# A change to a kernel

A Trainium2 kernel in Tile. Each change is traced through the code before it is run; then its result is given, and at the end why.

## The inputs

From the reference program:

~~~python
D_MODEL = 1024
BATCH = 1
SEQ = 512
DEPTH = 1
N_MEM = 256
GRID_W = 64
HY_W = 512
NA_HEADS = 8
NA_HEAD_DIM = 64
NA_W = NA_HEADS * NA_HEAD_DIM
NA_WIN_ROWS = 8
NA_WIN_COLS = 16
SC_W = 512
XA_HEADS = 4
XA_HEAD_DIM = D_MODEL // XA_HEADS
D_FF = 2816
HY_ORDER = 2
HY_EMB = 33
HY_HIDDEN = 64
HY_FAST_DECAY = 0.3
HY_SLOW_DECAY = 1.5
HY_TARGET = 1e-2
N_BRANCH = 3
EPS = 1e-6
PROJ_W = 3 * HY_W + 3 * NA_W + 3 * SC_W + N_BRANCH * D_MODEL
kernel_name = "hybrid_hyena_natten_shortconv_encoder"
_drawn_inputs = setup_inputs
def setup_inputs(seed: int = 0) -> dict:
    key = jax.random.key(seed)
    ks = jax.random.split(key, 24)
    def nrm(k, shape, scale):
        return jax.random.normal(k, shape, jnp.float32) * scale
    return {
        "x": nrm(ks[0], (BATCH, SEQ, D_MODEL), 1.0),
        "mem": nrm(ks[1], (BATCH, N_MEM, D_MODEL), 1.0),
        "norm_gains": 1.0 + nrm(ks[2], (DEPTH, 6, D_MODEL), 0.05),
        "mem_norm": 1.0 + nrm(ks[3], (DEPTH, D_MODEL), 0.05),
        "w_in": nrm(ks[4], (DEPTH, D_MODEL, PROJ_W), D_MODEL ** -0.5),
        "gate_bias": nrm(ks[5], (DEPTH, N_BRANCH, D_MODEL), 0.02),
        "hy_short_w": nrm(ks[6], (DEPTH, 3, 3 * HY_W), 3 ** -0.5),
        "hy_w1": nrm(ks[7], (DEPTH, HY_EMB, HY_HIDDEN), HY_EMB ** -0.5),
        "hy_b1": nrm(ks[8], (DEPTH, HY_HIDDEN), 0.02),
        "hy_w2": nrm(ks[9], (DEPTH, HY_HIDDEN, HY_HIDDEN), HY_HIDDEN ** -0.5),
        "hy_b2": nrm(ks[10], (DEPTH, HY_HIDDEN), 0.02),
        "hy_w3": nrm(ks[11], (DEPTH, HY_HIDDEN, 2 * HY_ORDER * HY_W), 0.05 * HY_HIDDEN ** -0.5),
        "hy_freq": 1.0 + nrm(ks[12], (DEPTH, 2, HY_HIDDEN), 0.05),
        "hy_bias": nrm(ks[13], (DEPTH, HY_ORDER, HY_W), 0.1),
        "na_rpb": nrm(ks[14], (DEPTH, NA_HEADS, 2 * NA_WIN_ROWS - 1, 2 * NA_WIN_COLS - 1), 0.02),
        "sc_conv_w": nrm(ks[15], (DEPTH, 3, SC_W), 3 ** -0.5),
        "w_branch": nrm(ks[16], (DEPTH, N_BRANCH, HY_W, D_MODEL), HY_W ** -0.5),
        "w_out": nrm(ks[17], (DEPTH, D_MODEL, D_MODEL), D_MODEL ** -0.5),
        "xa_wq": nrm(ks[18], (DEPTH, D_MODEL, D_MODEL), D_MODEL ** -0.5),
        "xa_wkv": nrm(ks[19], (DEPTH, D_MODEL, 2 * D_MODEL), D_MODEL ** -0.5),
        "xa_wo": nrm(ks[20], (DEPTH, D_MODEL, D_MODEL), D_MODEL ** -0.5),
        "ffn_up": nrm(ks[21], (DEPTH, D_MODEL, 2 * D_FF), D_MODEL ** -0.5),
        "ffn_conv": nrm(ks[22], (DEPTH, 3, 2 * D_FF), 3 ** -0.5),
        "ffn_down": nrm(ks[23], (DEPTH, D_FF, D_MODEL), D_FF ** -0.5),
    }
def setup_inputs(seed=0):
    import zlib
    import numpy as np
    out = dict(_drawn_inputs(seed))
    spreads = {}
    factors = {'gate_bias': 8.0, 'hy_b1': 8.0, 'hy_b2': 8.0, 'hy_freq': 8.0, 'na_rpb': 26.761}
    for name, (base, spread) in spreads.items():
        noise = np.random.default_rng([zlib.crc32(name.encode()), seed]).standard_normal(out[name].shape)
        drawn = base * np.exp(spread * noise) if base else spread * noise
        out[name] = __import__('jax').numpy.asarray(drawn.astype(out[name].dtype))
    for name, factor in factors.items():
        out[name] = (out[name] * factor).astype(out[name].dtype)
    return out
~~~

## The kernel

This version passes the check below. Parts that the changes do not touch are left out, as marked.

~~~python
from contextlib import ExitStack
from itertools import islice
import concourse.bass as bass
from concourse import mybir
F32 = mybir.dt.float32
F32R = mybir.dt.float32r
ACT = mybir.ActivationFunctionType
ALU = mybir.AluOpType
AX = mybir.AxisListType
PSUM = bass.MemoryType.PSUM
P = 128
L = 512
D = 1024
M = 256
KD = D // P
CH = 512
# ... lines 17 to 20 left out
GM = 0
GB = GM + 8
HYW = GB + 24
# ... lines 24 to 26 left out
def f(ap):
    return ap.bitcast(F32)
# ... lines 29 to 35 left out
class Trunk:
    def __init__(self, ctx, tc, d, dump=None):
# ... lines 38 to 40 left out
        self.base = ctx.enter_context(tc.tile_pool(name="base", bufs=1))
        self.dram = ctx.enter_context(tc.tile_pool(name="scratch", bufs=1, space=bass.MemoryType.DRAM))
        self.psum = ctx.enter_context(tc.tile_pool(name="psum", bufs=1, space=PSUM))
    def pool(self, name, **kw):
        return self.tc.tile_pool(name=name, bufs=1, reuse_waits="tile", **kw)
    def mm_bank(self):
        return self.psum.tile([P, 512], F32, tag="mm", bufs=4, name="mm")
    def aux_bank(self):
        return self.psum.tile([P, 512], F32, tag="aux", bufs=4, name="aux")
    def tmp(self, tag, shape=(P, 512), bufs=2, dtype=F32):
        return self.little.tile(list(shape), dtype, tag=tag, bufs=bufs, name=tag)
    def high(self, out, in_, scale=1.0):
        self.nc.scalar.activation(out=out, in_=in_, func=ACT.Copy, bias=0.0, scale=scale)
    def low(self, out, in_, high, eng=None):
        (eng or self.nc.vector).tensor_tensor(out=out, in0=in_, in1=f(high), op=ALU.subtract)
    def split(self, out_h, out_l, in_, eng=None):
        self.high(out_h, in_)
        self.low(out_l, in_, out_h, eng)
    def mm3(self, out, a, b, first, last):
        (ah, al), (bh, bl) = a, b
        mm = self.nc.tensor.matmul
        mm(out, ah, bh, start=first, stop=False)
        mm(out, ah, bl, start=False, stop=False)
        mm(out, al, bh, start=False, stop=last)
    def block(self, src):
        h = self.base.tile([P, 1024], F32R, tag="wh", bufs=4, name="wh")
        lo = self.base.tile([P, 1024], F32R, tag="wl", bufs=4, name="wl")
        self.load_split(h[:], lo[:], src)
        return h, lo
    def block_parts(self, src):
        raw, h, lo = (self.base.tile([P, 1024], t, tag=tag, bufs=n, name=tag) for tag, t, n in
# ... lines 72 to 76 left out
    def load_raw(self, src):
        raw = self.base.tile([P, 1024], F32, tag="wr", bufs=3, name="wr")
        self.nc.sync.dma_start(out=raw[:], in_=src)
        return raw
    def load_split(self, h, lo, src, eng=None):
        self.split(h, lo, self.load_raw(src)[:], eng)
    def colvec(self, c):
        return self.cols[:, c : c + 1]
    WARM = 10
    def first_constants(self):
        nc, b = self.nc, self.little
        self.ones = b.tile([P, P], F32, name="ones")
        nc.vector.memset(self.ones[:], 1.0)
        ps = self.aux_bank()
        for i in range(self.WARM):
            nc.tensor.matmul(ps[:, :P], self.ones[:], self.ones[:], start=i == 0, stop=i == self.WARM - 1)
        self.gain0 = b.tile([P, KD], F32, name="gain0")
        nc.sync.dma_start(out=self.gain0[:], in_=self.d["gain0"])
    def constants(self):
        nc, b, d = self.nc, self.little, self.d
        self.cols = b.tile([P, NCOL], F32, name="cols")
        nc.sync.dma_start(out=self.cols[:], in_=d["cols"])
        self.ident = b.tile([P, P], F32, name="ident")
        nc.sync.dma_start(out=self.ident[:], in_=d["ident"])
        self.eps = b.tile([P, 33], F32, name="eps")
        nc.vector.memset(self.eps[:, 0:1], EPS)
# ... lines 103 to 113 left out
    def token_squares(self, tot, n):
        ps = self.aux_bank()
        nt, last = n // P, len(tot) - 1
        for j in range(nt):
            for i, t in enumerate(tot):
                self.nc.tensor.matmul(ps[:, j : j + 1], t[:, j * P : (j + 1) * P], self.ones[:, 0:1],
                                      start=j == i == 0, stop=j == nt - 1 and i == last)
        return ps
    def token_rstd(self, pool, ssq, n):
        nc = self.nc
        nt = n // P
        r = self.rstd(ssq[:, :nt], nt)
        bc = self.aux_bank()
        dg = pool.tile([P, nt, P], F32, name="diag")
        nc.vector.tensor_tensor(out=dg[:], in0=shaped(self.ident[:], 0, [0, nt], [1, P]), in1=shaped(r, 0, [1, nt], [0, P]),
                                op=ALU.mult)
        nc.tensor.matmul(bc[:, :n], self.ones[:], dg[:].rearrange("p a b -> p (a b)"), start=True, stop=True)
        return bc, r
    def load_feature(self, pool, src, n, k):
        raw = pool.tile([P, n], F32, tag="nc_raw", bufs=KD, name="nc_raw")
        self.nc.sync.dma_start(out=raw[:], in_=src[:, k, :])
        return raw
    def squares(self, pool, raw, n, tot, square, add):
        sq = pool.tile([P, n], F32, tag="nc_sq", bufs=4, name="nc_sq")
        if square is self.nc.scalar:
            square.activation(out=sq[:], in_=raw[:], func=ACT.Square)
        else:
            square.tensor_tensor(out=sq[:], in0=raw[:], in1=raw[:], op=ALU.mult)
        if tot is not None:
            add.tensor_tensor(out=sq[:], in0=sq[:], in1=tot[:], op=ALU.add)
        return sq
    def normed(self, pool, keep, raw, bc, n, gcol, name):
        t = pool.tile([P, n], F32, tag="nc_sq", bufs=4, name="nc_t")
        self.nc.vector.scalar_tensor_tensor(out=t[:], in0=raw[:], scalar=self.colvec(gcol), in1=bc, op0=ALU.mult, op1=ALU.mult)
        h = keep.tile([P, n], F32R, tag=name + "h", bufs=KD, name=name + "h")
        lo = keep.tile([P, n], F32R, tag=name + "l", bufs=KD, name=name + "l")
        self.split(h[:], lo[:], t[:])
        return h, lo
    def norm_columns(self, pool, src, n, gcol, name, keep, out):
        raws, tot = [], None
        for k in range(KD):
# ... lines 155 to 202 stand in the diff
        for k in range(KD):
            c = slice(k * P, (k + 1) * P)
# ... lines 205 to 215 stand in the diff
        nc.scalar.activation(out=out, in_=ps, func=ACT.Copy, bias=0.0, scale=self.colvec(w1))
        nc.vector.scalar_tensor_tensor(
# ... lines 218 to 225 stand in the diff
            )
    def sine(self, pool, ps, rows, bcol, fcol):
        nc, v = self.nc, self.nc.vector
        a, t, n = (pool.tile([P, CH], F32, tag=tag, bufs=b, name=tag)[:rows, :] for tag, b in (("hfa", 2), ("hfb", 2), ("dec", 2)))
        sm = self.small
        v.tensor_scalar(out=a, in0=ps, scalar1=sm[:rows, bcol : bcol + 1], scalar2=sm[:rows, fcol : fcol + 1],
                        op0=ALU.add, op1=ALU.mult)
        magic = 12582912.0
        v.tensor_scalar(out=t, in0=a, scalar1=0.15915494309189535, scalar2=magic, op0=ALU.mult, op1=ALU.add)
        v.tensor_scalar(out=n, in0=t, scalar1=-magic, scalar2=None, op0=ALU.add)
        for c in (6.28125, 0.0019353071795864769):
            v.scalar_tensor_tensor(out=a, in0=n, scalar=-c, in1=a, op0=ALU.mult, op1=ALU.add)
# ... lines 238 to 260 stand in the diff
        self.low(hs[64:, :], h2[64:, :], hs[64:, :])
        yield hs
    def filter_mats(self, pool):
        nc, d = self.nc, self.d
        mats = {}
        for n in ("cos", "sin"):
            h, lo = (pool.tile([P, 1024], F32R, name=n + s) for s in "hl")
            for c in self.HALVES:
                raw = pool.tile([P, CH], F32, tag="kt", bufs=4, name="raw")
                nc.sync.dma_start(out=raw[:], in_=d["hy_" + n][:, c])
                self.split(h[:, c], lo[:, c], raw[:], nc.gpsimd)
            mats[n] = tuple(q[:].rearrange("p (a b) -> p a b", a=4) for q in (h, lo))
        self.kd = self.dram.tile([2, 2, P, 8, 256], F32, name="kd")
# ... lines 274 to 290 stand in the diff
            nc.sync.dma_start(out=dec[:], in_=d["decay"][:, t, :])
            part = []
            for i, n in enumerate("ab"):
                ps = self.aux_bank()
                c = slice(i * CH, (i + 1) * CH)
                tt = slice(t * P, (t + 1) * P)
                nc.tensor.matmul(ps[:], hs[:, tt], w3a[:, c], start=True, stop=False)
                nc.tensor.matmul(ps[:], hs[:, tt], w3b[:, c], start=False, stop=True)
                e = pool.tile([P, CH], F32, tag="hf" + n, bufs=2, name="hf")
                nc.vector.tensor_tensor(out=e[:], in0=ps[:], in1=dec[:], op=ALU.mult)
                part.append(e)
            if not t:
                s = part[0][0:1, :]
                nc.vector.tensor_tensor(out=s, in0=s, in1=part[1][0:1, :], op=ALU.add)
                nc.vector.scalar_tensor_tensor(out=s, in0=s, scalar=0.5, in1=bias[:], op0=ALU.mult, op1=ALU.add)
            for n, s in zip("ab", part):
                h = pool.tile([P, CH], F32R, tag="h" + n, bufs=4, name="h" + n)
                lo = pool.tile([P, CH], F32R, tag="l" + n, bufs=4, name="l" + n)
                self.split(h[:], lo[:], s[:])
                ab[n, t] = (h[:], lo[:])
        yield ab
    PLACES = ((0, 1), (6, 3), (4, 5), (2, 7))
    def spectra(self, pool, mats, ab, o):
        nc = self.nc
        half = slice(0, P), slice(P, 2 * P)
        for ri, (n, m) in enumerate((("a", "cos"), ("b", "sin"))):
            def product(tiles, fs):
                ps = self.aux_bank()
                for t in tiles:
                    self.mm3(ps[:], tuple(q[:, t, fs] for q in mats[m]), ab[n, t], t == tiles[0], t == tiles[-1])
                return ps
            four, two = product((0,), half[0]), product((1,), half[0])
            odd = [product((2, 3), half[ft]) for ft in range(2)]
            plus, minus = (pool.tile([P, CH], F32, tag="od", bufs=2, name="od") for _ in range(2))
            self.high(minus[:], two[:])
            nc.vector.tensor_tensor(out=plus[:], in0=four[:], in1=minus[:], op=ALU.add)
            nc.vector.tensor_tensor(out=minus[:], in0=four[:], in1=minus[:], op=ALU.subtract)
            for ft, ev in enumerate((plus, minus)):
                for side in range(2):
                    k = pool.tile([P, CH], F32, tag="kt", bufs=4, name="kt")
                    if not ri:
                        nc.vector.tensor_tensor(out=k[:], in0=ev[:], in1=odd[ft][:], op=ALU.subtract if side else ALU.add)
                    elif not side:
                        nc.vector.scalar_tensor_tensor(out=k[:], in0=odd[ft][:], scalar=-1.0, in1=ev[:], op0=ALU.mult, op1=ALU.subtract)
                    else:
                        nc.vector.tensor_tensor(out=k[:], in0=odd[ft][:], in1=ev[:], op=ALU.subtract)
                    nc.sync.dma_start(out=self.kd[o, :, :, self.PLACES[2 * side + ft][ri], :].rearrange("c p x -> p c x"),
                                      in_=k[:].rearrange("p (a b) -> p a b", a=2))
            yield
    def hyena_consts(self, pool):
        nc, d = self.nc, self.d
        self.waves = {}
        raws = [pool.tile([P, 2048], F32, tag="ab", bufs=2, name="raw") for _ in range(2)]
        for i, n in enumerate(("f", "e", "o")):
            raw = raws[i % 2][:, i // 2 * 1024 : (i // 2 + 1) * 1024]
            nc.sync.dma_start(out=raw, in_=d["hy_" + n])
# ... lines 347 to 356 stand in the diff
        sh, sl = (pool.tile([P, 4, 256], F32R, tag="s" + q, bufs=1, name="s" + q) for q in "hl")
        for i in range(2):
            tr = self.aux_bank()
            for r in range(4):
                nc.tensor.transpose(tr[:, r * P : (r + 1) * P], shaped(v[i][:], r, [4, P]), self.ident[:])
            cs = slice(i * P, (i + 1) * P)
            t3 = tr[:].rearrange("p (a b) -> p a b", a=4)
            self.split(sh[:, :, cs], sl[:, :, cs], t3)
        return sh, sl
    def conv_forward(self, pool, c, o, folded):
        nc, v = self.nc, self.nc.vector
        sh, sl = folded
        k = pool.tile([P, 8, 256], F32, tag="kst", bufs=1, name="kst")
        for i in range(2):
            nc.sync.dma_start(out=k[:, 4 * i : 4 * i + 4], in_=self.kd[o, c, :, 4 * i : 4 * i + 4])
        wh, wl = self.waves["f"]
        def sums(r):
            ps = self.aux_bank()
            for cs in range(2):
                w = slice((2 * r + cs) * P, (2 * r + cs + 1) * P)
                self.mm3(ps[:, cs * 256 : (cs + 1) * 256], (wh[:, w], wl[:, w]), (sh[:, r, :], sl[:, r, :]), cs == 0, cs == 1)
            return ps
        even, odd, plus = (pool.tile([P, 1024], F32, tag="fly" + q, bufs=1, name="fly") for q in "eop")
        for out, r in ((even, 0), (odd, 1)):
            low, high = out[:, 0:512], out[:, 512:1024]
# ... lines 382 to 384 left out
            if r:
                high = shaped(out[:], 768, [-256, 2], [1, 256])
# ... lines 387 to 394 left out
        a, b = (pool.tile([P, 2048], F32, tag="ab", bufs=2, name="ab") for _ in range(2))
# ... lines 396 to 402 left out
        for t, op, eng in ((a, ALU.add, v), (b, ALU.subtract, nc.gpsimd)):
            def part(i, step):
                return shaped(t[:], 256 * i, [256 * step, 2], [1, 256])
            eng.tensor_tensor(out=part(0, 4), in0=part(0, 4), in1=part(1, 4), op=op)
            eng.tensor_tensor(out=part(6, -4), in0=part(6, -4), in1=part(3, 4), op=op)
            eng.tensor_tensor(out=part(1, 2), in0=part(0, 6), in1=part(4, -2), op=ALU.add)
            eng.tensor_tensor(out=part(5, 2), in0=part(0, 6), in1=part(4, -2), op=ALU.subtract)
        return a, b
    def conv_split(self, pool, y):
        out = []
        for t, q in zip(y, "cs"):
            h, lo = (self.products.tile([P, 4, 256], F32R, tag="y" + q + s, bufs=1, name="y" + q + s) for s in "hl")
            self.split(h[:], lo[:], shaped(t[:], 256, [512, 4], [1, 256]))
            out.append((h, lo))
        return out
    def conv_back(self, y, gate):
        nc = self.nc
        for i in range(2):
            uw = self.aux_bank()
            for n, q in enumerate("eo"):
                for m in range(4):
                    ft, cs = m // 2, m % 2
                    part, c = 2 * n + ft, slice(i * P, (i + 1) * P)
                    fs = slice(m * 256, (m + 1) * 256)
                    self.mm3(uw[:, n * 256 : (n + 1) * 256], tuple(t[:, part, c] for t in y[cs]), tuple(t[:, fs] for t in self.waves[q]),
                             n == 0 and m == 0, n == 1 and m == 3)
            g = shaped(gate[i][:], 0, [1, 2], [2, 256])
# ... lines 430 to 483 stand in the diff
            if step >= 2:
                h, bp = (step - 2) // 2, step % 2
                if step % 4 == 2:
                    po = self.aux_bank()
                self.na_values(h, bp, turned.pop(step - 2), v, po)
                if step % 4 == 1:
                    hi, lo = (yp.tile([P, L], F32R, tag="yb" + q, bufs=4, name="yb" + q) for q in "hl")
                    src = shaped(po[:], 7 * 16 + 15, [128, 4], [-16, 8], [-1, 16])
                    nat = [[16, 4], [64, 8], [1, 16]]
                    self.high(shaped(hi[:], 0, *nat), src)
                    self.low(shaped(lo[:], 0, *nat), src, shaped(hi[:], 0, *nat))
                    out.append((hi[:], lo[:]))
            if 1 <= step < 17:
                turned[step - 1] = self.na_turn(pool, weights.pop(step - 1), step % 2)
            next(between, None)
# ... lines 499 to 506 stand in the diff
            qa = pool.tile([P, L], F32R, tag="qa", bufs=4, name="qa")
            src = shaped(pq[own, :], 7 * 64 + 15, [16, 4], [-64, 8], [-1, 16])
            self.high(qa[own, :].rearrange("p (b r c) -> p b r c", b=4, r=8), src)
            self.low(qa[oth, :].rearrange("p (b r c) -> p b r c", b=4, r=8), src,
                     qa[own, :].rearrange("p (b r c) -> p b r c", b=4, r=8))
            ka = pool.tile([P, L], F32R, tag="ka", bufs=4, name="ka")
            kb = pool.tile([P, L], F32R, tag="kb", bufs=3, name="kb")
            self.high(ka[own, :], pk[own, :])
            self.low(ka[oth, :], pk[own, :], ka[own, :])
            nc.sync.dma_start(out=f(kb[oth, :]), in_=f(ka[own, :]))
            nc.sync.dma_start(out=f(kb[own, :]), in_=f(ka[oth, :]))
            out.append([qa, ka, kb, None])
        return out
    def na_weights(self, pool, h, bp, head, mask):
        nc, d = self.nc, self.d
        qa, ka, kb, gm = head
        if gm is None:
            g = pool.tile([P, 8, 48], F32, tag="rpb", bufs=1, name="rpb")
            src = bass.AP(d["na_rpb"].tensor, d["na_rpb"].offset + h * 16 * 720, [[48, 8], [720, 16], [1, 384]])
            nc.sync.dma_start(out=g[:].rearrange("p r x -> p (r x)"), in_=src)
            gm = head[3] = []
            for i, x0 in enumerate((16, 8, 0)):
                t = pool.tile([P, 8, 32], F32, tag="gm", bufs=4, name="gm")
                nc.gpsimd.tensor_tensor(out=t[:], in0=g[:, :, x0 : x0 + 32], in1=shaped(mask[:], 32 * i, [0, 8], [1, 32]),
                                        op=ALU.add)
                gm.append(t)
        ps = self.aux_bank()
# ... lines 534 to 554 left out
        pt = pool.tile([P, 512], F32, tag="npt", bufs=2, name="npt")
# ... lines 556 to 567 left out
    def softmax(self, pool, out, s, scale):
        nc = self.nc
        nm, sm, rs = (self.tmp("smx" + q, (P, 2), bufs=4) for q in "msr")
        nc.vector.tensor_reduce(out=nm[:], in_=s[:], axis=AX.X, op=ALU.max, negate=True)
        if scale != 1.0:
            nc.vector.tensor_scalar(out=nm[:], in0=nm[:], scalar1=scale, scalar2=None, op0=ALU.mult)
        for i in range(2):
            nc.scalar.activation(out=out[:, i, :], in_=s[:, i, :], func=ACT.Exp, bias=nm[:, i : i + 1], scale=scale,
                                 accum_out=sm[:, i : i + 1])
        nc.vector.reciprocal(out=rs[:], in_=sm[:])
        for i in range(2):
            nc.vector.tensor_scalar(out=out[:, i, :], in0=out[:, i, :], scalar1=rs[:, i : i + 1], scalar2=1.0,
                                    op0=ALU.mult, op1=ALU.mult)
    def split_tiles(self, pool, name, ys):
        out = []
        for y in ys:
            h, lo = (pool.tile([P, L], F32R, tag=name + q, bufs=4, name=name + q) for q in "hl")
            self.split(h[:], lo[:], y[:])
            out.append((h[:], lo[:]))
# ... lines 587 to 594 stand in the diff
        for k in range(4):
            c = slice(i * 512 + k * P, i * 512 + (k + 1) * P)
            self.mm3(ps[:], (w[0][:, c], w[1][:, c]), y[k], k == 0, k == 3)
        return ps
    BESIDE = 14
    def merge_first(self, pool, dp, x, ya, yc, out):
        nc = self.nc
        gs, gb = [], []
        out.append((gs, gb))
        for i in range(2):
            gs.append(self.gate(pool, 0, 2 * dp + i, x, "gsum", 4))
            yield
        w = self.block(self.d["w_branch"][dp, 0])
# ... lines 608 to 610 left out
        yield
        gc = []
        for i in range(2):
            gc.append(self.gate(pool, 2, 2 * dp + i, x, "gtmp", 2))
            yield
        w = self.block(self.d["w_branch"][dp, 2])
        for i in range(2):
            ps = self.branch(w, i, yc)
            nc.vector.tensor_tensor(out=gc[i][:], in0=ps[:], in1=gc[i][:], op=ALU.mult)
            nc.gpsimd.tensor_tensor(out=gs[i][:], in0=gs[i][:], in1=gc[i][:], op=ALU.add)
# ... lines 621 to 637 left out
    def token_product(self, wres, src, lhs, gain, gain2, ht, between=()):
# ... lines 639 to 648 left out
        late = []
        for j in range(4):
            js = slice(j * P, (j + 1) * P)
            banks = []
# ... lines 653 to 671 left out
    def rstd_sqrt(self, ssq, rest=None):
        nc, v = self.nc, self.nc.vector
        bias = self.eps[:, 0:1]
        if rest is not None:
            e = self.tmp("rste", (P, 1), bufs=4)
            v.tensor_scalar(out=e[:], in0=rest, scalar1=1.0 / D, scalar2=EPS, op0=ALU.mult, op1=ALU.add)
            bias = e[:]
# ... lines 679 to 688 left out
    HALVES = (slice(0, 512), slice(512, 1024))
# ... lines 690 to 710 left out
        h, lo = (t[:, j // 2] for t in ht)
# ... lines 712 to 737 left out
    def memory_values(self, vm, mem, n):
        banks = [self.mm_bank() for _ in range(2)]
        for kp in range(4):
# ... lines 741 to 752 left out
        ps = self.mm_bank()
        self.project_all(ps, w, ht)
        h, lo = (pool.tile([P, L], F32R, tag="qo" + s, bufs=10, name="xq") for s in "hl")
# ... lines 756 to 826 left out
    LATE = 6
    def mlp_down(self, yp, act):
# ... lines 829 to 832 left out
        for n in range(2):
            banks = [self.mm_bank() for _ in range(4)]
            ws = []
# ... lines 836 to 839 left out
            late = self.LATE if n else 0
            for kp in range(KF // 2):
                ws.append(self.block(d["ffn_down"][n, kp]))
                for k in (2 * kp, 2 * kp + 1):
                    if k < KF - late:
                        for j in range(4):
                            one(j, k)
            for j in range(4):
                for k in range(KF - late, KF):
                    one(j, k)
                junk = yp.tile([P, 512], F32, tag="y1", bufs=2, name="y1")
                self.square_sum(acc[j][:, n : n + 1], banks[j][:], junk[:])
                nc.vector.tensor_tensor(out=ys[n][j][:], in0=banks[j][:], in1=gain[:, n * 512 : (n + 1) * 512], op=ALU.mult)
# ... lines 853 to 855 left out
                x = self.xr[j]
                rows = slice(j * P, (j + 1) * P)
                for i, c in enumerate(self.HALVES):
                    nc.vector.scalar_tensor_tensor(out=x[:, c], in0=ys[i][j][:], scalar=r[:, 0:1], in1=x[:, c],
                                                   op0=ALU.mult, op1=ALU.add)
                    nc.sync.dma_start(out=d["out"][rows, c], in_=x[:, c])
    def go(self):
        tc, nc, d = self.tc, self.nc, self.d
        right, left = ExitStack(), ExitStack()
        def on_right(name):
# ... lines 866 to 915 stand in the diff
        fill = beside()
        with self.pool("products") as self.products, self.pool("spectral") as sp:
            self.hyena_consts(sp)
            parts = ((0, 0), (0, 1), (1, 0), (1, 1))
            last = None
            for n, (o, c) in enumerate(parts):
                next(fill)
                y = self.conv_forward(sp, c, o, folded)
                next(fill)
                if last:
                    self.conv_back(*last)
                next(fill)
                if n < 3:
                    o2, c2 = parts[n + 1]
                    folded = self.conv_in(hy, vx[4 * o2 + 2 * c2 : 4 * o2 + 2 * c2 + 2])
                last = self.conv_split(sp, y), vx[4 * o + 4 + 2 * c : 4 * o + 6 + 2 * c]
            next(fill)
            next(fill)
            self.conv_back(*last)
            for _ in fill:
                pass
        yp = on_right("y")
        ya = self.split_tiles(yp, "ya", vx[8:])
        yc = self.split_tiles(yp, "yc", yc)
        left.close()
        gp = on_right("gates")
        with self.pool("natten") as na:
            first = []
# ... lines 944 to 947 left out
        for n, _ in enumerate(gates, self.BESIDE + 1):
# ... lines 949 to 1011 left out
def host(a):
# ... lines 1013 to 1025 left out
    w_in = a["w_in"][0]
# ... lines 1027 to 1056 left out
    dec = np.exp((-t * deltas).astype(np.float64)).astype(f32)[order]
# ... lines 1058 to 1079 left out
    at = np.arange(32)[None, :]
    mask = []
    for b, base in ((0, 0), (1, 8), (3, 32)):
        first = np.clip(16 * b + back - 8, 0, 48) - base
# ... lines 1084 to 1100 left out
~~~

## The check

Each version is built for the chip and then run in the instruction-level simulator with its race detector on. The run must end, and the outputs must be finite and agree with the reference within bounds. A version can fail by a data race, a semaphore race, a deadlock, NaN or inf, wrong values, a read of memory that it has not written, or a refusal by the build. The simulator fills memory that was never written with NaN and refuses most reads of bytes that still belong to an earlier tile. Tile gives a tile its slot at its first write; tiles of one tag take their slots in the order in which the code first writes them, while other ready work may be reordered; a deadlock over slots is found when the kernel is built.

## Change 1, to the kernel above

~~~diff
--- before.py
+++ after.py
@@ -155,48 +155,79 @@
             raws.append(self.load_feature(pool, src, n, k))
             tot = self.squares(pool, raws[k], n, tot, self.nc.scalar, self.nc.vector)
         yield
-        bc, _ = self.token_rstd(pool, self.token_squares([tot], n), n)
+        bc, _ = self.token_rstd(pool, self.token_squares([tot[:]], n), n)
         out += zip(*[self.normed(pool, keep, raws[k], bc[:, :n], n, gcol + k, name) for k in range(KD)])
         yield
-    def open_input(self, pool, keep, ahead):
-        nc = self.nc
-        xh, xl, blocks, raws = [], [], [], []
+    def open_input(self, pn, pf, keep, ahead, small):
+        nc = self.nc
+        eh, el, raws = [], [], []
+        def feature():
+            k = len(raws)
+            raws.append(self.load_feature(pn, self.d["xt"], L, k))
+            g = self.gain0[:, k : k + 1]
+            h = pf.tile([P, L], F32R, tag="h" + "ab"[k // 4], bufs=4, name="eh")
+            lo = pf.tile([P, L], F32R, tag="l" + "ab"[k // 4], bufs=4, name="el")
+            self.high(h[:], raws[k][:], g)
+            nc.vector.scalar_tensor_tensor(out=lo[:], in0=raws[k][:], scalar=g, in1=f(h[:]), op0=ALU.mult, op1=ALU.subtract)
+            eh.append(h)
+            el.append(lo)
+        banks = [self.mm_bank() for _ in range(4)]
+        ws = []
+        def part(b, ks):
+            h, lo = ws[b]
+            for k in ks:
+                c = slice(k * P, (k + 1) * P)
+                self.mm3(banks[b][:], (h[:, c], lo[:, c]), (eh[k][:], el[k][:]), k == 0, k == KD - 1)
         first = self.block_parts(ahead[0])
+        feature()
+        ws.append(next(first))
+        feature()
+        next(first)
+        feature()
+        ws.append(self.block(ahead[1]))
+        feature()
+        ws.append(self.block(ahead[2]))
+        for k in range(4, KD):
+            feature()
+        small()
+        self.constants()
+        ws.append(self.block(ahead[3]))
+        part(0, range(4))
+        part(1, range(4))
+        part(2, range(4))
+        sine = self.filter_net(pf, self.hy)
+        next(sine)
+        for k in range(4, KD):
+            for b in range(3):
+                part(b, (k,))
+        wide = [pf.tile([P, 1024], F32, tag="w3" + n, bufs=1, name="sq") for n in "ab"]
+        sq = [pn.tile([P, L], F32, tag="nc_sq", bufs=4, name="nc_sq")[:] for _ in range(4)] + [t[:, c] for t in wide for c in self.HALVES]
         for k in range(KD):
-            if k < 2:
-                blocks = [next(first)]
-            if k in (2, 5):
-                blocks.append(self.block(ahead[len(blocks)]))
-            raws.append(self.load_feature(pool, self.d["xt"], L, k))
-            if k == 1:
-                self.constants()
-            g = self.gain0[:, k : k + 1]
+            nc.scalar.activation(out=sq[k], in_=raws[k][:], func=ACT.Square)
+        next(sine)
+        ssq = self.token_squares(sq, L)
+        part(3, range(4))
+        bc, r = self.token_rstd(pn, ssq, L)
+        part(3, range(4, KD))
+        self.token_scale = pf.tile([P, P], F32, name="token_scale")
+        nc.vector.tensor_copy(out=self.token_scale[:, 0:4], in_=r)
+        scale = pf.tile([P, L], F32, name="scale")
+        self.high(scale[:], bc[:])
+        def scaled(b):
+            t = self.tap() if b == 3 else pf.tile([P, L], F32, tag="scaled", bufs=3, name="scaled")
+            nc.vector.tensor_tensor(out=t[:], in0=banks[b][:], in1=scale[:], op=ALU.mult)
+            return t
+        def norm(k):
+            t = pn.tile([P, L], F32, tag="nc_sq", bufs=4, name="nc_t")
+            nc.vector.scalar_tensor_tensor(out=t[:], in0=raws[k][:], scalar=self.gain0[:, k : k + 1], in1=scale[:],
+                                           op0=ALU.mult, op1=ALU.mult)
             h = keep.tile([P, L], F32R, tag="xh", bufs=KD, name="xh")
             lo = keep.tile([P, L], F32R, tag="xl", bufs=KD, name="xl")
-            self.high(h[:], raws[k][:], g)
-            nc.vector.scalar_tensor_tensor(out=lo[:], in0=raws[k][:], scalar=g, in1=f(h[:]), op0=ALU.mult, op1=ALU.subtract)
-            xh.append(h)
-            xl.append(lo)
-        tot = []
-        for k in range(KD):
-            late = k >= 4
-            sq = self.squares(pool, raws[k], L, tot.pop() if k % 4 else None, nc.scalar if k % 2 else nc.vector,
-                              nc.vector if late else nc.gpsimd)
-            tot.append(sq)
-        banks = [self.project(w, (xh, xl)) for w in blocks[:2]]
-        ssq = self.token_squares(tot, L)
-        banks.append(self.project(blocks[2], (xh, xl)))
-        bc, r = self.token_rstd(pool, ssq, L)
-        self.token_scale = keep.tile([P, P], F32, name="token_scale")
-        nc.vector.tensor_copy(out=self.token_scale[:, 0:4], in_=r)
-        self.scale = keep.tile([P, L], F32, name="scale")
-        self.high(self.scale[:], bc[:])
-        self.keep = keep
-        return (xh, xl), banks
-    def scaled(self, ps):
-        t = self.keep.tile([P, L], F32, tag="scaled", bufs=2, name="scaled")
-        self.nc.vector.tensor_tensor(out=t[:], in0=ps[:], in1=self.scale[:], op=ALU.mult)
-        return t
+            self.split(h[:], lo[:], t[:])
+            return h, lo
+        return (eh, el), scaled, norm, sine
+    def tap(self):
+        return self.ht.tile([P, L], F32, tag="tap", bufs=1, name="tap")
     def project(self, src, x, n=L):
         h, lo = self.block(src) if isinstance(src, bass.AP) else src
         ps = self.mm_bank()
@@ -205,11 +236,12 @@
             self.mm3(ps[:, :n], (h[:, c], lo[:, c]), (x[0][k][:], x[1][k][:]), k == 0, k == KD - 1)
         return ps
     def projections(self, srcs, x):
-        ws = [self.block(src) for src in srcs[:2]]
-        for i in range(len(srcs)):
-            if i + 2 < len(srcs):
-                ws.append(self.block(srcs[i + 2]))
-            yield self.project(ws[i], x)
+        srcs = iter(srcs)
+        ws = [self.block(src) for src in islice(srcs, 2)]
+        yield
+        while ws:
+            ws += [self.block(src) for src in islice(srcs, 1)]
+            yield self.project(ws.pop(0), x)
     def conv3(self, out, ps, col, spare=False):
         nc = self.nc
         w0, w1, w2 = col
@@ -218,8 +250,9 @@
             out=out[:, 1:L], in0=ps[:, 0 : L - 1], scalar=self.colvec(w0), in1=out[:, 1:L], op0=ALU.mult, op1=ALU.add
         )
         if spare:
-            self.high(ps[:, 1:L], ps[:, 1:L], self.colvec(w2))
-            nc.gpsimd.tensor_tensor(out=out[:, 0 : L - 1], in0=out[:, 0 : L - 1], in1=ps[:, 1:L], op=ALU.add)
+            t = self.tap()
+            self.high(t[:, 1:L], ps[:, 1:L], self.colvec(w2))
+            nc.gpsimd.tensor_tensor(out=out[:, 0 : L - 1], in0=out[:, 0 : L - 1], in1=t[:, 1:L], op=ALU.add)
         else:
             nc.vector.scalar_tensor_tensor(
                 out=out[:, 0 : L - 1], in0=ps[:, 1:L], scalar=self.colvec(w2), in1=out[:, 0 : L - 1], op0=ALU.mult, op1=ALU.add
@@ -238,23 +271,24 @@
         v.tensor_scalar(out=t, in0=a, scalar1=PI, scalar2=-PI, op0=ALU.min, op1=ALU.max)
         nc.scalar.activation(out=n, in_=t, func=ACT.Sin)
         return n
+    def filter_small(self, pool):
+        d = self.d
+        self.small = pool.tile([P, 64], F32, name="hysmall")
+        self.z = pool.tile([P, CH], F32, tag="dec", bufs=2, name="z")
+        self.w12 = pool.tile([33, 64], F32, name="w1"), pool.tile([64, P], F32, name="w2")
+        for out, n in ((self.small[:, 0:4], "small"), (self.w12[0][:], "w1"), (self.w12[1][:], "w2")):
+            self.nc.sync.dma_start(out=out, in_=d["hy_" + n])
+        self.nc.sync.dma_start(out=self.z[:33, :], in_=d["z"])
     def filter_net(self, pool, keep):
-        nc, d = self.nc, self.d
-        sm = pool.tile([P, 64], F32, name="hysmall")
-        nc.sync.dma_start(out=sm[:, 0:4], in_=d["hy_small"])
-        self.small = sm
-        z = pool.tile([P, CH], F32, tag="dec", bufs=2, name="z")
-        nc.sync.dma_start(out=z[:33, :], in_=d["z"])
-        w1 = pool.tile([33, 64], F32, name="w1")
-        nc.sync.dma_start(out=w1[:], in_=d["hy_w1"])
-        w2 = pool.tile([64, P], F32, name="w2")
-        nc.sync.dma_start(out=w2[:], in_=d["hy_w2"])
+        nc = self.nc
+        w1, w2 = self.w12
         ps = self.aux_bank()
-        nc.tensor.matmul(ps[:64, :], w1[:], z[:33, :], start=True, stop=True)
+        nc.tensor.matmul(ps[:64, :], w1[:], self.z[:33, :], start=True, stop=True)
         h1 = self.sine(pool, ps[:64, :], 64, 0, 1)
         yield
         ps = self.aux_bank()
         nc.tensor.matmul(ps[:], w2[:], h1, start=True, stop=True)
+        yield
         h2 = self.sine(pool, ps[:], P, 2, 3)
         hs = keep.tile([P, L], F32, tag="vx2", bufs=4, name="h2s")[:].bitcast(F32R)
         self.high(hs, h2)
@@ -274,17 +308,15 @@
         return mats
     def filter_taps(self, pool, hs, o):
         nc, d = self.nc, self.d
-        bias = self.mats.tile([1, CH], F32, tag="od", bufs=2, name="hybias")
-        nc.sync.dma_start(out=bias[:], in_=d["hy_bias"][:, o, :])
-        w3a = pool.tile([P, 1024], F32R, name="w3a")
-        w3b = pool.tile([P, 1024], F32R, name="w3b")
+        w3a, w3b = (pool.tile([P, 1024], F32R, tag="w3" + n, bufs=1, name="w3" + n) for n in "ab")
         raw = self.load_raw(d["hy_w3"][o])
         w3 = pool.tile([P, 1024], F32, tag="w3", bufs=1, name="w3")
         for i, op in enumerate((ALU.add, ALU.subtract)):
             nc.gpsimd.tensor_tensor(out=w3[:, i * CH : (i + 1) * CH], in0=raw[:, 0:CH], in1=raw[:, CH:], op=op)
-        self.split(w3a[:64, :], w3b[:64, :], w3[:64, :], nc.gpsimd)
-        self.split(w3b[64:, :], w3a[64:, :], w3[64:, :], nc.gpsimd)
+        self.split(w3a[:], w3b[:], w3[:], nc.gpsimd)
         yield
+        bias = self.mats.tile([1, CH], F32, tag="od", bufs=2, name="hybias")
+        nc.sync.dma_start(out=bias[:], in_=d["hy_bias"][:, o, :])
         ab = {}
         for t in range(4):
             dec = pool.tile([P, CH], F32, tag="dec", bufs=2, name="dec")
@@ -347,10 +379,9 @@
             h, lo = (pool.tile([P, 1024], F32R, name="wave" + n + q) for q in "hl")
             self.split(h[:], lo[:], raw, nc.gpsimd if i else None)
             self.waves[n] = (h, lo)
-    def hyena_project(self, pool, blk, ps):
-        got = self.scaled(ps)
+    def hyena_project(self, pool, blk, got):
         t = pool.tile([P, L], F32, tag="vx%d" % (blk // 4), bufs=4, name="vx")
-        self.conv3(t[:], got[:], [HYW + tap * 12 + blk for tap in range(3)], blk not in (0, 1, 4))
+        self.conv3(t[:], got[:], [HYW + tap * 12 + blk for tap in range(3)], blk not in (0, 1, 4, 5))
         return t
     def conv_in(self, pool, v):
         nc = self.nc
@@ -430,54 +461,54 @@
             nc.vector.tensor_tensor(out=g, in0=uw[:].rearrange("p (a b) -> p a b", a=2), in1=g, op=ALU.mult)
     def short_conv(self, pool, banks, i, out):
         nc = self.nc
-        cg = self.scaled(next(banks))
+        cg = pool.tile([P, L], F32, tag="scg", bufs=1, name="scg")
+        self.high(cg[:], next(banks)[:])
         yield
-        px = self.scaled(next(banks))
         cx = pool.tile([P, L], F32, tag="scx", bufs=1, name="scx")
-        nc.gpsimd.tensor_tensor(out=cx[:], in0=px[:], in1=cg[:], op=ALU.mult)
+        nc.vector.tensor_tensor(out=cx[:], in0=next(banks)[:], in1=cg[:], op=ALU.mult)
         t = pool.tile([P, L], F32, tag="sct", bufs=1, name="sct")
         self.conv3(t[:], cx[:], [SCW + tap * 4 + i for tap in range(3)])
         yield
-        pb = self.scaled(next(banks))
         y = pool.tile([P, L], F32, tag="yc", bufs=4, name="yc")
-        nc.gpsimd.tensor_tensor(out=y[:], in0=pb[:], in1=t[:], op=ALU.mult)
+        nc.vector.tensor_tensor(out=y[:], in0=next(banks)[:], in1=t[:], op=ALU.mult)
         out.append(y)
         yield
     BASES = (0, 8, 24, 32)
-    def values(self, pool, x):
+    def values(self, pool, x, ws):
         nc = self.nc
         banks = [self.mm_bank() for _ in range(4)]
         for kp in range(4):
-            h, lo = self.block(self.d["w_v"][0, kp])
+            h, lo = ws[kp]
             for kk in range(2):
                 k = 2 * kp + kk
                 c = slice(kk * 512, (kk + 1) * 512)
                 for j in range(4):
                     js = slice(j * P, (j + 1) * P)
                     self.mm3(banks[j][:], tuple(x[s][k][:, js] for s in range(2)), (h[:, c], lo[:, c]), k == 0, k == KD - 1)
-        vd = self.dram.tile([8, 64, CH], F32, name="vd")
+        self.vd = self.dram.tile([8, 64, CH], F32, name="vd")
         for j in range(4):
-            t = pool.tile([P, CH], F32, tag="npt", bufs=2, name="vraw")
+            t = pool.tile([P, CH], F32, tag="scaled", bufs=3, name="vraw")
             self.high(t[:], banks[j][:], self.token_scale[:, j : j + 1])
-            nc.sync.dma_start(out=vd[2 * j : 2 * j + 2], in_=t[:])
+            nc.sync.dma_start(out=self.vd[2 * j : 2 * j + 2], in_=t[:])
+    def value_tiles(self, pool):
         v = {}
         for b in range(4):
             for j in range(2):
                 t = pool.tile([P, CH], F32, tag="v", bufs=8, name="v")
-                nc.sync.dma_start(out=t[:], in_=vd[4 * j : 4 * j + 4, self.BASES[b] : self.BASES[b] + 32, :])
+                self.nc.sync.dma_start(out=t[:], in_=self.vd[4 * j : 4 * j + 4, self.BASES[b] : self.BASES[b] + 32, :])
                 v[b, j] = t
         return v
     def natten(self, pool, yp, x, between):
         nc, d = self.nc, self.d
         mask = pool.tile([P, 4, 32], F32, name="mask")
         nc.sync.dma_start(out=mask[:, 0:3], in_=d["na_mask"])
-        out, heads, weights, turned, v = [], {}, {}, {}, None
+        v = self.value_tiles(pool)
+        out, heads, weights, turned = [], {}, {}, {}
         for step in range(18):
             h, bp = step // 2, step % 2
             if step < 16:
                 if not step:
                     heads[0], heads[1] = self.na_project(pool, 0, x)
-                    v = self.values(pool, x)
                 if step % 4 == 2 and step < 12:
                     heads[h + 1], heads[h + 2] = self.na_project(pool, step // 4 + 1, x)
                 weights[step] = self.na_weights(pool, h, bp, heads[h], mask)
@@ -499,8 +530,8 @@
         return out
     def na_project(self, pool, hp, x):
         nc, d = self.nc, self.d
-        pq = self.scaled(self.project(d["w_in"][12 + hp], x))
-        pk = self.scaled(self.project(d["w_in"][16 + hp], x))
+        pq = self.project(d["w_in"][12 + hp], x)
+        pk = self.project(d["w_in"][16 + hp], x)
         out = []
         for e in range(2):
             own, oth = slice(64 * e, 64 * e + 64), slice(64 - 64 * e, 128 - 64 * e)
@@ -587,8 +618,8 @@
         return out
     def gate(self, pool, b, dt, x, tag, bufs):
         g = pool.tile([P, L], F32, tag=tag, bufs=bufs, name=tag)
-        self.nc.vector.tensor_tensor(out=g[:], in0=self.project(self.d["w_in"][36 + 8 * b + dt], x)[:], in1=self.scale[:], op=ALU.mult)
-        self.nc.scalar.activation(out=g[:], in_=g[:], func=ACT.Sigmoid, bias=self.colvec(GB + 8 * b + dt), scale=1.0)
+        ps = self.project(self.d["w_in"][36 + 8 * b + dt], x)
+        self.nc.scalar.activation(out=g[:], in_=ps[:], func=ACT.Sigmoid, bias=self.colvec(GB + 8 * b + dt), scale=1.0)
         return g
     def branch(self, w, i, y):
         ps = self.mm_bank()
@@ -866,50 +897,62 @@
             return right.enter_context(self.pool(name, side="right"))
         def on_left(name):
             return left.enter_context(self.pool(name))
-        hp = on_right("ht")
-        hy = on_left("hyena")
+        hp = self.ht = on_right("ht")
+        hy = self.hy = on_left("hyena")
         w_in = d["w_in"]
         vx = [None] * 12
-        with self.pool("norm1") as pn:
-            self.first_constants()
-            mine = [0, 1, 4, 5, 8, 9]
-            x, early = self.open_input(pn, hp, [w_in[i] for i in mine])
-        early = dict(zip(mine, early))
-        def columns(*blocks):
-            for i in blocks:
-                vx[i] = self.hyena_project(hy, i, early[i] if i in early else self.project(w_in[i], x))
-        with self.pool("mats") as self.mats, self.pool("filters") as pf:
-            net = self.filter_net(pf, hy)
-            next(net)
-            columns(0, 1)
-            hs = next(net)
-            columns(4, 5)
-            mats = self.filter_mats(self.mats)
-            taps = self.filter_taps(pf, hs, 0)
-            next(taps)
-            columns(8)
-            ab = next(taps)
-            columns(9)
-            sp = self.spectra(self.mats, mats, ab, 0)
-            next(sp)
-            columns(2)
-            next(sp)
-            folded = self.conv_in(hy, [vx[0], vx[1]])
-            taps = self.filter_taps(pf, hs, 1)
-            next(taps)
-            ab = next(taps)
-            columns(3)
-            sp = self.spectra(self.mats, mats, ab, 1)
-            next(sp)
-            columns(6)
-            next(sp)
-        columns(7)
+        early = (0, 1, 4, 5)
+        def column(i, ps):
+            vx[i] = self.hyena_project(hy, i, ps)
+        with self.pool("filters", side="right") as pf:
+            with self.pool("norm1") as pn:
+                self.first_constants()
+                raw, scaled, norm, sine = self.open_input(pn, pf, hp, [w_in[i] for i in early], lambda: self.filter_small(pf))
+                got = [scaled(b) for b in range(3)]
+                wv = [self.block(d["w_v"][0, 0])]
+                got.append(scaled(3))
+                hs = next(sine)
+                taps = self.filter_taps(pf, hs, 0)
+                wv.append(self.block(d["w_v"][0, 1]))
+                x = [norm(k) for k in range(4)]
+                wv.append(self.block(d["w_v"][0, 2]))
+                x += [norm(k) for k in range(4, KD)]
+                x = tuple(zip(*x))
+                next(taps)
+                wv.append(self.block(d["w_v"][0, 3]))
+            for i, ps in zip(early, got):
+                column(i, ps)
+            self.values(pf, raw, wv)
+            hyena = (8, 9, 2, 3, 6, 7, 10, 11)
+            banks = self.projections([w_in[i] for i in hyena + (28, 32, 24, 29, 33, 25, 30, 34, 26, 31, 35, 27)], x)
+            blocks = iter(hyena)
+            def columns():
+                column(next(blocks), next(banks))
+            with self.pool("mats") as self.mats:
+                next(banks)
+                mats = self.filter_mats(self.mats)
+                ab = next(taps)
+                columns()
+                sp = self.spectra(self.mats, mats, ab, 0)
+                next(sp)
+                columns()
+                next(sp)
+                folded = self.conv_in(hy, [vx[0], vx[1]])
+                taps = self.filter_taps(pf, hs, 1)
+                next(taps)
+                columns()
+                ab = next(taps)
+                columns()
+                sp = self.spectra(self.mats, mats, ab, 1)
+                next(sp)
+                columns()
+                next(sp)
+        columns()
         yc = []
         sc = on_left("short")
         def beside():
-            banks = self.projections([w_in[i] for i in (10, 11, 28, 32, 24, 29, 33, 25, 30, 34, 26, 31, 35, 27)], x)
             for i in (10, 11):
-                vx[i] = self.hyena_project(hy, i, next(banks))
+                columns()
                 yield
             for i in range(4):
                 yield from self.short_conv(sc, banks, i, yc)
~~~

### Trace

1. Hunks in order.
 - `norm_columns`: passes `[tot[:]]`.
 - `open_input`: `eh`/`el` under tags `ha`,`hb`,`la`,`lb` (pool `pf`), four mm banks, squares in `nc_sq` and `w3a`/`w3b`, `scale`, `scaled`, `norm`, `tap`.
 - `projections`: primed generator. `conv3`: spare path goes through `tap`.
 - `filter_small`/`filter_net`: loads moved out, one more yield. `filter_taps`: whole-tile split, `bias` moved after the yield.
 - `hyena_project`, `short_conv`, `na_project`, `gate`: read projection banks directly.
 - `values` takes ready blocks; `value_tiles` is separate.
 - `go`: pools reordered, `filters` on the right.

2. Squares. `sq` has 4 tiles `nc_sq` plus 2x2 halves of `wide`, 8 = KD. `token_squares` runs j=0..3 with i=0..7; start is only at j=i=0 and stop at j=3, i=7. Does column 1, lacking start, add to stale data? The Trainium skill (PSUM) says the first start clears the bits of the whole bank over the written quadrants, and a later matmul overwrites where the bit is clear. Each column is overwritten once and then accumulated. Closed.

3. Accumulation in `banks`. `part(0..2, range(4))` then k=4..7 per bank, then `part(3, ...)`. Each bank gets start at k=0 and stop at k=7 in its own 2 KiB bank, so interleaving clears nobody's bits. `ws[0]` is the first `next(first)`; the second `next(first)` comes before any `part`. The yield lines are left out, but the old code rebound to the later yield of the same `h, lo` tiles. Order of ws appends: 0, 1, 2, 3, matching early (0,1,4,5).

4. Weight slots. `wh` has 4: ws[0..3]. `wv[0]` is fifth and needs ws[0], whose last read is `part(0,(7,))`, already written. `wv[3]` needs ws[3], last read in `part(3, range(4, KD))`, also earlier. At `values` four wv blocks are live, and only afterwards does `next(banks)` load two. In the steady state `ws +=` one makes three live. No hoarded fifth block.

5. `pf` tags. `ha` has 4 slots: eh[0..3]; `hb`: eh[4..7]. `filter_taps` reuses `ha`..`lb` in its second part, run by `ab = next(taps)`. Would that wait on a tile still to be read? The last readers of eh/el are in `self.values(pf, raw, wv)`, which precedes it. The first `next(taps)` touches only `w3a`,`w3b`,`w3`; `wide` was last read by `token_squares` earlier. Closed.

6. `dec` (2 slots): z, h1, then h2 needing z free (read by the first matmul), then dec t=0 needing h1 free (read by the w2 matmul), t=1 needing h2 free (read into `hs` before). `hfa`/`hfb` advance likewise. Generator: first next gives h1, second issues the w2 matmul, third gives `hs`; `go` makes that third call. Aux banks: warm-up, z product, w2 product, ssq, then bc as fifth takes the warm-up bank, which has no reader left. No cycle.

7. Does the new `w3a`/`w3b` layout alter the product? `hs` holds high in rows 0-63 and low in 64-127. Old sums: hi·Wh+lo·Wl and hi·Wl+lo·Wh. New: hi·Wh+lo·Wh and hi·Wl+lo·Wl. Total is the same, given the doubled rows the old form also needed.

8. `scaled` (3 slots): b=0,1,2; `got[3]` goes to `tap` (1 slot). Early blocks 0,1,4,5 are exactly the non-spare ones, so none calls `tap()` while `got[3]` is pending. `column(5, ...)` reads it before block 8 writes `tap`. `values` then takes `scaled` for vraw after all early columns were read. In the spare path columns 1..511 of `tap` are written and those are read; column 0 is not read.

9. Scaling. Later projections use x from `norm`: raw·gain·scale, then split; dropping `scaled` there is equivalent. `values` uses unscaled `raw` and multiplies rows by `token_scale`. Early columns multiply by `scale`. Each path is scaled exactly once.

10. Engine legality. GpSimd in `conv3` now reads `tap`, SBUF. In `short_conv` the products moved to Vector with one PSUM and one SBUF input; `cg` is copied to SBUF first. `low` in `na_project` has `src` in PSUM and `qa` in SBUF. `gate` reads PSUM on Scalar. The PSUM page permits these and limits Vector to one PSUM tensor input.

11. Column counts. `next(banks)` primes with None before any `columns()`. Calls: 8,9,2,3,6 in `mats`, 7 after, 10,11 in `beside`: 8. Four `short_conv` take 12 more: 20 sources, 20 uses. Order 28,32,24 matches cg, x, b. `conv_in` for vx[0], vx[1] follows their columns; vx[2], vx[3] exist before spectral. `vx2` has 4 slots: hs, 8, 9, 10, then 11 needs hs, last read in the second taps. Closed. `beside` still yields 2+12=14 times.

12. Pool lifetime. Right: ht, filters; left: hyena, norm1, then mats. norm1 closes before mats opens, mats before filters, then `short`: each side is last-in first-out. `self.mats` is used by `bias` only after the yield, when mats is open. `token_scale` and `scale` live in pf and are last read in `values`/`norm`. `vd` is in DRAM, written by DMA and read later through the same tile, so Tile orders it.

13. Space with filters and mats open, bytes: weight tags in base 45056; ht 32768+2048=34816; hyena 24576+8192=32768; filters: 32768 (ha..lb)+12288 (hfa,hfb,dec)+12288 (w3*)+1024 (small,w1,w2)+512+2048+6144=67072; mats 16384+8192+4096=28672. Sum 208384 against about 212992, leaving 4608 for `little` and unseen tiles. `little` shows ones 512, ident 512, gain0 32, eps about 160, the columns table and small temporaries. Is that enough? The old spectral phase was: base 45056, ht 39424, hyena 32768, short 12288, products 16384, spectral 24576+16384+8192+12288=61440, total 207360, with the same `little`. The new total is 1024 above a total that fitted; the new spectral phase is 204800. NCOL is left out, so the last kilobyte cannot be shown, but a table of a few hundred columns fits.

14. Missing names: `self.scale`, `self.keep` are gone; every printed user is changed. `self.ht`, `self.hy` are set before `open_input` and `conv3` use them. Users in left-out lines cannot be judged.

15. Weighing: no printed step fails. The riskiest new access is the reuse of `tap` and of `ha`..`lb`; it is closed by `column(i, ps)` and `self.values(pf, raw, wv)` standing before the reusing calls. Residual risk is the space total and unseen lines. The forecast is a pass.

Verdict before the run: it passes the check (chance of passing: 82 in 100).

### Result

The version passed the check. It also gave the right result on a Trainium2 chip.

## Why change 1 passed

A near version deadlocked:

~~~text
DeadlockException: Deadlock detected!
Tile tap_479 (needed by I-480, InstActivation from kernel.py::53) is waiting for a slot of tag 'tap' (without tag= or offset=, a tile's tag is its name) of pool 'ht' (bufs=1); all of that tag's slots are held by tap_373.
Tile wh_1230 (needed by I-1234, InstActivation from kernel.py::53) is waiting for a slot of tag 'wh' (without tag= or offset=, a tile's tag is its name) of pool 'base' (bufs=4); all of that tag's slots are held by wh_1013, wh_1089, wh_1167, wh_892.
[cut]
~~~

From that version to this one:

~~~diff
--- before.py
+++ after.py
@@ -382,5 +382,5 @@
     def hyena_project(self, pool, blk, got):
         t = pool.tile([P, L], F32, tag="vx%d" % (blk // 4), bufs=4, name="vx")
-        self.conv3(t[:], got[:], [HYW + tap * 12 + blk for tap in range(3)], blk not in (0, 1, 4))
+        self.conv3(t[:], got[:], [HYW + tap * 12 + blk for tap in range(3)], blk not in (0, 1, 4, 5))
         return t
     def conv_in(self, pool, v):
~~~

`open_input` puts the fourth early product in the only `tap` slot: `t = self.tap() if b == 3 else ...`. That tile is `got[3]`, the input of block 5, and its last reads are in block 5's own `conv3`. With `spare` true, `conv3` would call `t = self.tap()` and run `self.high(t[:, 1:L], ps[:, 1:L], self.colvec(w2))`, where `ps` is the old `tap` tile. The new tile needs the slot before this activation can write, and the slot is freed only after the activation has read: a cycle inside one instruction.

The tuple `(0, 1, 4, 5)` in `hyena_project` sends block 5 down the Vector branch, which needs no second `tap`. Block 8, the first spare block, asks for `tap` after block 5's reads and can wait for them.

The near version had `(0, 1, 4)`. Its message fits: `tap_479`, needed by the activation I-480, waits on `tap_373` with `bufs=1`. That `tap_373` is `got[3]` is likely, since the message does not name it so. The `wh_1230` line is likely a consequence of the stalled work. The deciding rule, that a tile needs a slot of its tag at its first write and the tag has only `bufs` of them (one for `tap`), comes from the message and the stated check.

The trace in hindsight. The forecast was right. Step 8 decided it: blocks 0, 1, 4, 5 are "exactly the non-spare ones", so none calls `tap()` while `got[3]` is pending.

Step 5 is false in "touches only `w3a`,`w3b`,`w3`": the first `next(taps)` also calls `load_raw`, which takes a `wr` slot.

Step 15 credits `column(i, ps)` standing before the reusing calls; the near version had that order too and deadlocked, so the 5 in the tuple is the protection.

The byte sums in step 13 recount correctly; its fit rested on the left-out NCOL and a guess at the table's width. Steps 3 and 14 also leaned on left-out lines. The passing build and check settle those doubts for this kernel, and the chip run gave the right result.

To carry over. When a change routes a helper's input and its scratch tile through one tag with `bufs=1`, check every call whose input is that tile: no instruction of the helper that reads the input may itself be the first write of a new tile of that tag, or depend on that write, so look at the flag that selects the scratch path.
